# Mixers phase: window and selected attention values accumulated in transposed form, lifted to SBUF and turned back on the tensor engine, with a reordered step plan

A Trainium2 kernel in raw Bass, reviewed for correctness before it was run.

## The reference

~~~python
import numpy as np
import jax
import jax.numpy as jnp
from jax import lax
D_MODEL = 1024
BATCH = 1
SEQ = 2048
DEPTH = 1
HEAD_DIM = 64
RET_WIDTH = D_MODEL // 4
RET_HEADS = RET_WIDTH // HEAD_DIM
RET_CHUNK = 128
CONV_WIDTH = D_MODEL // 4
CONV_K = 3
NSA_WIDTH = D_MODEL // 2
NSA_HEADS = NSA_WIDTH // HEAD_DIM
NSA_KV_GROUPS = 2
NSA_HPG = NSA_HEADS // NSA_KV_GROUPS
NSA_KV_WIDTH = NSA_KV_GROUPS * HEAD_DIM
CMP_LEN = 32
CMP_STRIDE = 16
SLC_LEN = 64
SLC_TOPK = 8
SLC_QBLOCK = 32
WIN_LEN = 256
WIN_QBLOCK = 128
MIX_WIDTH = RET_WIDTH + CONV_WIDTH + NSA_WIDTH
D_FF = 4 * D_MODEL
XPOS_BASE = 10000.0
EPS = 1e-6
NEG_INF = -1e30
FORCE_BONUS = 1e4
IN_WIDTHS = (RET_WIDTH,) * 4 + (CONV_WIDTH,) * 3 + (NSA_WIDTH,) + (NSA_KV_WIDTH,) * 6 + (3 * NSA_HEADS,)
IN_WIDTH = sum(IN_WIDTHS)
kernel_name = 'hybrid_retnet_shortconv_nsa_block'
def rms_norm(x, gain=None):
    xf = x.astype(jnp.float32)
    y = xf * lax.rsqrt(jnp.mean(xf * xf, axis=-1, keepdims=True) + EPS)
    if gain is not None:
        y = y * gain.astype(jnp.float32)
    return y.astype(x.dtype)
def masked_softmax(scores, mask):
    s = jnp.where(mask, scores.astype(jnp.float32), NEG_INF)
    p = jnp.exp(s - jnp.max(s, axis=-1, keepdims=True)) * mask
    return p / jnp.maximum(jnp.sum(p, axis=-1, keepdims=True), 1e-30)
def xpos_rotate(x, cos, sin):
    x1 = x[..., 0::2]
    x2 = x[..., 1::2]
    rot = jnp.stack((-x2, x1), axis=-1).reshape(x.shape)
    return x * cos + rot * sin
def retention(q, k, v, g):
    b, s, _ = q.shape
    h, d, c = RET_HEADS, HEAD_DIM, RET_CHUNK
    n = s // c
    pos = jnp.arange(s, dtype=jnp.float32)
    inv_freq = 1.0 / (XPOS_BASE ** jnp.linspace(0.0, 1.0, d // 2, dtype=jnp.float32))
    ang = jnp.repeat(pos[:, None] * inv_freq[None, :], 2, axis=-1)[:, None, :]
    cos = jnp.cos(ang).astype(q.dtype)
    sin = jnp.sin(ang).astype(q.dtype)
    qh = xpos_rotate(q.reshape(b, s, h, d), cos, sin)
    kh = xpos_rotate(k.reshape(b, s, h, d), cos, sin) * (d ** -0.5)
    def to_chunks(t):
        return t.reshape(b, n, c, h, d).transpose(0, 3, 1, 2, 4)
    qc, kc, vc = to_chunks(qh), to_chunks(kh), to_chunks(v.reshape(b, s, h, d))
    log_gamma = jnp.log(1.0 - 2.0 ** (-5.0 - jnp.arange(h, dtype=jnp.float32)))
    idx = jnp.arange(c, dtype=jnp.float32)
    rel = idx[:, None] - idx[None, :]
    intra_decay = jnp.where(rel >= 0, jnp.exp(log_gamma[:, None, None] * jnp.maximum(rel, 0.0)), 0.0)
    scores = jnp.einsum('bhncd,bhnmd->bhncm', qc, kc) * intra_decay[:, None]
    intra = jnp.einsum('bhncm,bhnmd->bhncd', scores, vc)
    k_decay = jnp.exp(log_gamma[:, None] * (c - 1.0 - idx))[:, None, :, None]
    q_decay = jnp.exp(log_gamma[:, None] * (idx + 1.0))[:, None, :, None]
    chunk_decay = jnp.exp(log_gamma * c)[:, None, None]
    kv = jnp.einsum('bhncd,bhnce->nbhde', kc * k_decay, vc)
    def step(state, kv_n):
        return state * chunk_decay + kv_n, state
    _, prev = lax.scan(step, jnp.zeros(kv.shape[1:], kv.dtype), kv)
    cross = jnp.einsum('bhncd,nbhde->bhnce', qc * q_decay, prev)
    o = (intra + cross).transpose(0, 2, 3, 1, 4).reshape(b, s, h, d)
    o = rms_norm(o).reshape(b, s, h * d)
    return (jax.nn.silu(g) * o).astype(q.dtype)
def short_conv(b_gate, c_gate, h_in, conv_w):
    u = c_gate * h_in
    y = lax.conv_general_dilated(u, conv_w[:, None, :].astype(u.dtype), window_strides=(1,),
                                 padding=[(CONV_K - 1, 0)], dimension_numbers=('NWC', 'WIO', 'NWC'),
                                 feature_group_count=u.shape[-1])
    return b_gate * y
def nsa(q, k_c, v_c, k_s, v_s, k_w, v_w, gate_logits, q_gain, k_gain,
        pe_k, w1_k, w2_k, pe_v, w1_v, w2_v):
    b, s, _ = q.shape
    G, hpg, d = NSA_KV_GROUPS, NSA_HPG, HEAD_DIM
    qh = rms_norm(q.reshape(b, s, G, hpg, d), q_gain) * (d ** -0.5)
    qh = qh.transpose(0, 2, 3, 1, 4)
    t_pos = jnp.arange(s)
    def kv_heads(t):
        return t.reshape(b, s, G, d)
    n_cmp = (s - CMP_LEN) // CMP_STRIDE + 1
    win_idx = np.arange(n_cmp)[:, None] * CMP_STRIDE + np.arange(CMP_LEN)[None, :]
    def compress(t, pe, w1, w2):
        blocks = kv_heads(t)[:, win_idx] + pe[None, None, :, None, :]
        flat = blocks.transpose(0, 1, 3, 2, 4).reshape(b, n_cmp, G, CMP_LEN * d)
        return jax.nn.silu(flat @ w1) @ w2
    k_cmp = rms_norm(compress(k_c, pe_k, w1_k, w2_k), k_gain)
    v_cmp = compress(v_c, pe_v, w1_v, w2_v)
    cmp_end = jnp.arange(n_cmp) * CMP_STRIDE + CMP_LEN - 1
    cmp_mask = cmp_end[None, :] <= t_pos[:, None]
    p_cmp = masked_softmax(jnp.einsum('bghsd,bngd->bghsn', qh, k_cmp), cmp_mask)
    o_cmp = jnp.einsum('bghsn,bngd->bghsd', p_cmp.astype(v_cmp.dtype), v_cmp)
    n_slc = s // SLC_LEN
    n_sel = min(SLC_TOPK, n_slc)
    cs = np.arange(n_cmp)[:, None] * CMP_STRIDE
    ss = np.arange(n_slc)[None, :] * SLC_LEN
    overlap = np.clip(np.minimum(cs + CMP_LEN, ss + SLC_LEN) - np.maximum(cs, ss), 0, None)
    overlap = jnp.asarray(overlap.astype(np.float32) / CMP_LEN)
    imp = jnp.einsum('bghsn,nj->bgsj', p_cmp, overlap)
    t_blk = t_pos // SLC_LEN
    j = jnp.arange(n_slc)
    eligible = j[None, :] <= t_blk[:, None]
    forced = (j[None, :] == 0) | (j[None, :] == t_blk[:, None]) | (j[None, :] == t_blk[:, None] - 1)
    sel_score = jnp.where(eligible, imp + FORCE_BONUS * forced, -1.0)
    _, sel_idx = lax.top_k(sel_score, n_sel)
    ks_blk = rms_norm(kv_heads(k_s), k_gain).transpose(0, 2, 1, 3).reshape(b, G, n_slc, SLC_LEN, d)
    vs_blk = kv_heads(v_s).transpose(0, 2, 1, 3).reshape(b, G, n_slc, SLC_LEN, d)
    gather = jax.vmap(jax.vmap(lambda blocks, ix: blocks[ix]))
    nq = s // SLC_QBLOCK
    n_keys = n_sel * SLC_LEN
    q_sw = qh.reshape(b, G, hpg, nq, SLC_QBLOCK, d).transpose(3, 0, 1, 2, 4, 5)
    idx_sw = sel_idx.reshape(b, G, nq, SLC_QBLOCK, n_sel).transpose(2, 0, 1, 3, 4)
    def sel_block(args):
        q_b, idx_b, blk = args
        t = blk * SLC_QBLOCK + jnp.arange(SLC_QBLOCK)
        k_g = gather(ks_blk, idx_b).reshape(b, G, SLC_QBLOCK, n_keys, d)
        v_g = gather(vs_blk, idx_b).reshape(b, G, SLC_QBLOCK, n_keys, d)
        key_pos = (idx_b[..., None] * SLC_LEN + jnp.arange(SLC_LEN)).reshape(b, G, SLC_QBLOCK, n_keys)
        mask = (key_pos <= t[:, None])[:, :, None]
        p = masked_softmax(jnp.einsum('bghqd,bgqkd->bghqk', q_b, k_g), mask)
        return jnp.einsum('bghqk,bgqkd->bghqd', p.astype(v_g.dtype), v_g)
    o_slc = lax.map(sel_block, (q_sw, idx_sw, jnp.arange(nq)))
    o_slc = o_slc.transpose(1, 2, 3, 0, 4, 5).reshape(b, G, hpg, s, d)
    nb = s // WIN_QBLOCK
    nw = WIN_LEN // WIN_QBLOCK
    def band(t):
        tp = jnp.pad(t.transpose(0, 2, 1, 3), ((0, 0), (0, 0), (WIN_LEN, 0), (0, 0)))
        tp = tp.reshape(b, G, nb + nw, WIN_QBLOCK, d)
        return jnp.concatenate([tp[:, :, i:i + nb] for i in range(nw + 1)], axis=3)
    kw_band = band(rms_norm(kv_heads(k_w), k_gain))
    vw_band = band(kv_heads(v_w))
    q_win = qh.reshape(b, G, hpg, nb, WIN_QBLOCK, d)
    qpos = jnp.arange(nb)[:, None] * WIN_QBLOCK + jnp.arange(WIN_QBLOCK)[None, :]
    kpos = jnp.arange(nb)[:, None] * WIN_QBLOCK - WIN_LEN + jnp.arange((nw + 1) * WIN_QBLOCK)[None, :]
    kp = kpos[:, None, :]
    qp = qpos[:, :, None]
    win_mask = (kp <= qp) & (kp > qp - WIN_LEN) & (kp >= 0)
    p_win = masked_softmax(jnp.einsum('bghiqd,bgikd->bghiqk', q_win, kw_band), win_mask)
    o_win = jnp.einsum('bghiqk,bgikd->bghiqd', p_win.astype(vw_band.dtype), vw_band).reshape(b, G, hpg, s, d)
    gates = jax.nn.sigmoid(gate_logits.astype(jnp.float32)).reshape(b, s, NSA_HEADS, 3).astype(q.dtype)
    def to_bshd(o):
        return o.transpose(0, 3, 1, 2, 4).reshape(b, s, NSA_HEADS, d)
    o = (gates[..., 0:1] * to_bshd(o_cmp) + gates[..., 1:2] * to_bshd(o_slc)
         + gates[..., 2:3] * to_bshd(o_win))
    return o.reshape(b, s, NSA_WIDTH)
def setup_inputs(seed: int = 0) -> dict:
    key = jax.random.key(seed)
    ks = jax.random.split(key, 18)
    f32 = jnp.float32
    def nrm(k, shape, scale):
        return jax.random.normal(k, shape, f32) * scale
    return {
        'x': nrm(ks[0], (BATCH, SEQ, D_MODEL), 1.0),
        'norm_mix': 1.0 + nrm(ks[1], (DEPTH, D_MODEL), 0.05),
        'w_in': nrm(ks[2], (DEPTH, D_MODEL, IN_WIDTH), D_MODEL ** -0.5),
        'conv_w': nrm(ks[3], (DEPTH, CONV_K, CONV_WIDTH), CONV_K ** -0.5),
        'nsa_q_norm': 1.0 + nrm(ks[4], (DEPTH, HEAD_DIM), 0.05),
        'nsa_k_norm': 1.0 + nrm(ks[5], (DEPTH, HEAD_DIM), 0.05),
        'cmp_pe_k': nrm(ks[6], (DEPTH, CMP_LEN, HEAD_DIM), 0.1),
        'cmp_w1_k': nrm(ks[7], (DEPTH, CMP_LEN * HEAD_DIM, HEAD_DIM), (CMP_LEN * HEAD_DIM) ** -0.5),
        'cmp_w2_k': nrm(ks[8], (DEPTH, HEAD_DIM, HEAD_DIM), HEAD_DIM ** -0.5),
        'cmp_pe_v': nrm(ks[9], (DEPTH, CMP_LEN, HEAD_DIM), 0.1),
        'cmp_w1_v': nrm(ks[10], (DEPTH, CMP_LEN * HEAD_DIM, HEAD_DIM), (CMP_LEN * HEAD_DIM) ** -0.5),
        'cmp_w2_v': nrm(ks[11], (DEPTH, HEAD_DIM, HEAD_DIM), HEAD_DIM ** -0.5),
        'w_out': nrm(ks[12], (DEPTH, MIX_WIDTH, D_MODEL), MIX_WIDTH ** -0.5),
        'norm_mlp': 1.0 + nrm(ks[13], (DEPTH, D_MODEL), 0.05),
        'w_up': nrm(ks[14], (DEPTH, D_MODEL, D_FF), D_MODEL ** -0.5),
        'w_down': nrm(ks[15], (DEPTH, D_FF, D_MODEL), D_FF ** -0.5),
    }
def reference(x, norm_mix, w_in, conv_w, nsa_q_norm, nsa_k_norm, cmp_pe_k, cmp_w1_k, cmp_w2_k,
              cmp_pe_v, cmp_w1_v, cmp_w2_v, w_out, norm_mlp, w_up, w_down):
    split_points = [int(v) for v in np.cumsum(IN_WIDTHS)[:-1]]
    for l in range(DEPTH):
        h = rms_norm(x, norm_mix[l])
        z = jnp.einsum('bsd,de->bse', h, w_in[l])
        (r_q, r_k, r_v, r_g, c_b, c_c, c_h, n_q, n_kc, n_vc, n_ks, n_vs, n_kw, n_vw, n_g) = jnp.split(
            z, split_points, axis=-1)
        y_ret = retention(r_q, r_k, r_v, r_g)
        y_conv = short_conv(c_b, c_c, c_h, conv_w[l])
        y_nsa = nsa(n_q, n_kc, n_vc, n_ks, n_vs, n_kw, n_vw, n_g, nsa_q_norm[l], nsa_k_norm[l],
                    cmp_pe_k[l], cmp_w1_k[l], cmp_w2_k[l], cmp_pe_v[l], cmp_w1_v[l], cmp_w2_v[l])
        mixed = jnp.concatenate([y_ret, y_conv, y_nsa], axis=-1)
        x = x + jnp.einsum('bse,ed->bsd', mixed, w_out[l])
        h = rms_norm(x, norm_mlp[l])
        x = x + jnp.einsum('bsf,fd->bsd', jnp.square(jax.nn.relu(jnp.einsum('bsd,df->bsf', h, w_up[l]))), w_down[l])
    return x
_drawn_inputs = setup_inputs
def setup_inputs(seed=0):
    import zlib
    import numpy as np
    out = dict(_drawn_inputs(seed))
    spreads = {}
    factors = {'nsa_q_norm': 8.0, 'nsa_k_norm': 8.0, 'cmp_pe_k': 8.0, 'cmp_pe_v': 3.375}
    for name, (base, spread) in spreads.items():
        noise = np.random.default_rng([zlib.crc32(name.encode()), seed]).standard_normal(out[name].shape)
        drawn = base * np.exp(spread * noise) if base else spread * noise
        out[name] = jnp.asarray(drawn.astype(out[name].dtype))
    for name, factor in factors.items():
        out[name] = (out[name] * factor).astype(out[name].dtype)
    return out
~~~

## The kernel before

This version passed the check below.

Parts that the change does not touch are left out, as marked.

~~~python
from contextlib import ExitStack
import numpy as np
import concourse.bass as bass
from concourse import mybir
ALU = mybir.AluOpType
ACT = mybir.ActivationFunctionType
F32 = mybir.dt.float32
F32R = mybir.dt.float32r
BF16 = mybir.dt.bfloat16
AX_X = mybir.AxisListType.X
P = 128
BANK = 512
EPS = 1e-6
class Space:
    def __init__(self, nc, stack, phase):
        self.nc, self.stack, self.phase = nc, stack, phase
    def sb(self, name, shape, dt=F32):
        return self.stack.enter_context(self.nc.sbuf_tensor(f"{self.phase}_{name}", shape, dt))
    def ps(self, name, shape, dt=F32):
        return self.stack.enter_context(self.nc.psum_tensor(f"{self.phase}_{name}", shape, dt))
    def sem(self, name):
        return self.stack.enter_context(self.nc.semaphore(f"{self.phase}_{name}"))
    def sems(self, name, n):
        return [self.sem(f"{name}{i}") for i in range(n)]
def projection_phase(nc, x, norm_mix, w_in, identity, z):
    S, D = x.shape
    N = w_in.shape[1]
    KT = D // P
    HALVES = 2
    TT = S // P // HALVES
    NB = 9
    BW = N // NB
    RING = 3
    GB = D // BANK
    ZR = 4
    XR = 4
    assert HALVES == 2 and NB // RING == 3
    assert BW * NB == N and BW % 2 == 0 and NB % RING == 0 and TT % ZR == 0
    with ExitStack() as stack:
# ... lines 40 to 78 left out
        def _(sp):
            AHEAD = RING - 1
# ... lines 81 to 84 left out
            def store_z(n, half, col):
                for t in range(TT):
                    s = t % ZR
                    sp.wait_ge(copied, n * TT + (t + 1 + ZR))
                    sp.dma_start(z[(half * TT + t) * P:(half * TT + t + 1) * P, bass.ds(col, BW)],
                                 z_out[:, s, :]).then_inc(z_free[s], 16)
            sp.dma_start(ident[:, :], identity).then_inc(const_in, 16)
            sp.dma_start(gain[:, :], norm_mix.partition_broadcast(P)).then_inc(const_in, 16)
            for n in range(AHEAD):
# ... lines 94 to 109 left out
        def _(act):
            def split_hi(n, u, j):
                act.wait_ge(w_loaded[u], j * 16 + 16)
                act.wait_ge(product, (n + 1) * TT)
                nc.scalar.copy(w_hi[:, u, :, :], w_raw[:, u, :, :]).then_inc(w_hi_done, 1)
            def load_x(n):
                if n < HALVES * TT:
# ... lines 117 to 125 left out
            def high(n):
                act.wait_ge(transposed, n + 1)
                c = n % TT * P
                for g in range(GB):
                    copy = nc.scalar.copy(h_hi[:, 4 * g:4 * g + 4, c:c + P],
                                          tp[n % 2 * GB + g][:, :].rearrange("p (k c) -> p k c", c=P))
                copy.then_inc(hi_done, 1)
            act.sem_inc(product, RING * TT)
            for n in range(XR):
# ... lines 135 to 240 left out
        def _(pe):
# ... lines 242 to 264 left out
            for half in range(HALVES):
# ... lines 266 to 277 left out
                for t in range(TT):
                    multiply(first + NB - 1, (NB - 1) % RING, t)
                    if half == 0 and t >= 1:
                        transpose(TT + t - 1)
                if half == 0:
                    transpose(2 * TT - 1)
def chain(eng, done):
    count = [0]
    def link(instruction):
        count[0] += 1
        instruction.then_inc(done, 1)
        eng.wait_ge(done, count[0])
    return link
MASKED = -1e30
HEAD = 64
RET_HEADS = 4
GROUPS = 2
HPG = 4
NSA_HEADS = GROUPS * HPG
STRIDE, CMP_LEN, SLC_LEN, TOPK = 16, 32, 64, 8
RQ, RK, RV, RG = 0, 256, 512, 768
CB_, CC, CH = 1024, 1280, 1536
NQ = 1792
NKC, NVC, NKS, NVS, NKW, NVW = 2304, 2432, 2560, 2688, 2816, 2944
NG = 3072
WIN_TILES = 256 // P + 1
WR = WIN_TILES + 1
QR = 3
MAX_ROW = 96
BLOCK_ROWS = 64
class Constants:
    def __init__(self, m, S, conv_width):
        self.ident = m.sb("ident", [P, P])
        self.ident_bf = m.sb("ident_bf", [P, P], BF16)
        self.ones = m.sb("ones", [P, P], F32R)
        self.cmp_mask = m.sb("cmp_mask", [P, S], BF16)
        self.causal = m.sb("causal", [P, P], BF16)
        self.beyond = m.sb("beyond", [P, P], BF16)
        self.decay = m.sb("decay", [P, RET_HEADS, P])
        self.row_decay = m.sb("row_decay", [P, 3, RET_HEADS])
        self.conv_taps = m.sb("conv_taps", [P, 3, conv_width])
        self.q_gains = m.sb("q_gains", [P, HEAD])
        self.k_gains = m.sb("k_gains", [P, HEAD])
        self.kz = m.sb("kz", [P, RET_HEADS, P])
        self.zk = m.sb("zk", [P, RET_HEADS, P])
        self.qa_w = m.sb("qa_w", [P, QR, NSA_HEADS, P], F32R)
        self.qa_s = m.sb("qa_s", [P, QR, NSA_HEADS, P], F32R)
        self.ka_s = m.sb("ka_s", [P, GROUPS, S], F32R)
        self.ka_w = m.sb("ka_w", [P, GROUPS, WR * P], F32R)
        self.v_s = m.sb("v_s", [P, S // P, GROUPS, HEAD + 1])
        self.v_w = m.sb("v_w", [P, WR, GROUPS, HEAD + 1])
def compress_phase(nc, z, weights, conv_w, q_gain, k_gain, tables, consts, keys, values):
    S = z.shape[0]
    NT = S // P
    NBLK = S // SLC_LEN
    NW = (S - CMP_LEN) // STRIDE + 1
    KINDS = 2
    with ExitStack() as stack:
        m = Space(nc, stack, "cmp")
        ident = consts.ident
        block_rows = m.sb("block_rows", [P, S])
        kv = m.sb("kv", [P, NT, KINDS * P])
        kvT = m.sb("kvT", [P, KINDS, S])
# ... lines 341 to 355 left out
        pack = m.sb("pack", [P, GROUPS, P])
        banks = [m.ps(f"bank{i}", [P, BANK]) for i in range(7)]
        bias_ps = m.ps("bias_ps", [P, BANK])
        ident_in = m.sem("ident_in")
# ... lines 360 to 384 left out
        TOTAL = 16 * KINDS * 3 * GROUPS
        CONSTS = 8
        @block.sync
        def _(sp):
            sp.dma_start(ident[:, :], tables["identity"]).then_inc(ident_in, 16)
            sp.dma_start(kv[:, :, :], z[:, NKC:NKC + KINDS * P].rearrange("(t p) c -> p t c", p=P)).then_inc(kv_in, 16)
            sp.wait_ge(cleared, 1)
# ... lines 392 to 405 left out
            for g in range(GROUPS):
                sp.dma_start(values[:, g, HEAD:], tables["overlap"]).then_inc(overlap_in, 16)
            sp.wait_ge(overlap_in, 16 * GROUPS)
            sp.wait_ge(consts_in, 16 * CONSTS)
# ... lines 410 to 482 left out
        def _(act):
            for n in range(KINDS * NT // 4):
                act.wait_ge(transposed, n + 1)
                j, t0 = divmod(4 * n, NT)
                nc.scalar.copy(kvT[:, j, t0 * P:(t0 + 4) * P], banks[n % len(banks)][:, :]).then_inc(copied, 1)
            act.wait_ge(consts_in, 16 * CONSTS)
            for g in range(GROUPS):
# ... lines 490 to 500 left out
        def _(dve):
# ... lines 502 to 506 left out
            for j in range(KINDS):
                copy = nc.vector.tensor_copy(peT[:, j, :], bias_ps[:, j * P:j * P + CMP_LEN])
            copy.then_inc(pe_copied, 1)
            dve.wait_ge(bias_sum, 1)
            nc.vector.tensor_copy(bias[:, :], bias_ps[:, 2 * P:2 * P + KINDS]).then_inc(bias_set, 1)
# ... lines 512 to 519 left out
            out = banks[5][0:NW, 0:KINDS * GROUPS * HEAD].rearrange("p (j g d) -> p j g d", j=KINDS, g=GROUPS)
            nc.vector.tensor_copy(values[0:NW, :, 0:HEAD], out[:, 1, :, :])
            link(nc.vector.tensor_copy(kc[0:NW, :, :], out[:, 0, :, :]))
            link(nc.vector.memset(ssq[:, :], 1.0))
            link(nc.vector.tensor_tensor(sq[0:NW, :, :], kc[0:NW, :, :], kc[0:NW, :, :], ALU.mult))
            nc.vector.tensor_reduce(ssq[0:NW, :], sq[0:NW, :, :], AX_X, ALU.add).then_inc(squares, 1)
            dve.wait_ge(powered, 1)
            link(nc.vector.tensor_tensor(kc[0:NW, :, :], kc[0:NW, :, :],
                                         rstd[0:NW, :].unsqueeze(2).to_broadcast([NW, GROUPS, HEAD]), ALU.mult))
            link(nc.vector.tensor_tensor(kc[0:NW, :, :], kc[0:NW, :, :],
                                         gain[0:NW, :].unsqueeze(1).to_broadcast([NW, GROUPS, HEAD]), ALU.mult))
            nc.vector.tensor_copy(pack[0:NW, :, HEAD:], kc[0:NW, :, :])
            nc.vector.tensor_copy(pack[0:NW, :, 0:HEAD], kc[0:NW, :, :]).then_inc(packed, 1)
            dve.wait_ge(packT, 1)
            bank = banks[6][:, 0:GROUPS * P].rearrange("p (g n) -> p g n", g=GROUPS)
            link(nc.vector.tensor_copy(keys[:, :, :], bank))
CMP, SLC, WIN = 0, 1, 2
NBLKS = 32
VCOLS = {CMP: HEAD + NBLKS, WIN: HEAD + 1, SLC: HEAD + 1}
PIECES = ("squares", "fill qq", "sums", "read qq", "gates", "fill kz", "normalise k", "read kz",
          "normalise q", "high", "low", "fill scores", "read scores", "fill output", "read output", "fill k", "read k",
          "fill q0", "read q0", "fill q1", "read q1", "output sums")
FILLS = [piece[5:] for piece in PIECES if piece.startswith("fill")]
DVE_FILLS = ("scores", "output")
def merge(a, b):
    done_a = done_b = 0
    merged = []
    while done_a < len(a) or done_b < len(b):
        if done_b == len(b) or (done_a < len(a) and (2 * done_a + 1) * len(b) <= (2 * done_b + 1) * len(a)):
            merged.append(a[done_a])
            done_a += 1
        else:
            merged.append(b[done_b])
            done_b += 1
    return merged
class Plan:
    def __init__(self, tiles):
        units = tiles * GROUPS
        first = self.front(0) + self.select(0) + self.front(1) + self.selected_maxima(0)
        self.steps = self.prep(0) + merge(first, self.prep(1))
        for u in range(units):
            i, g = divmod(u, GROUPS)
            own = [("scores", u, SLC, 0)]
            for j in range(1, i + 1):
                own += [("scores", u, SLC, j), ("values", u, SLC, j - 1)]
            ahead = []
            if u + 2 < units:
                pieces = self.prep(i + 2) if i + 2 < tiles else []
                half = len(pieces) // GROUPS
                ahead = merge(self.front(u + 2), pieces[g * half:(g + 1) * half])
            self.steps += own[:1]
            if u + 1 < units:
                self.steps += self.select(u + 1)
                ahead = merge(self.selected_maxima(u + 1), ahead)
            if u >= 1:
                self.steps.append(("post", u - 1, SLC))
            self.steps += own[1:5] + merge(own[5:], ahead) + [("values", u, SLC, i)]
        self.steps.append(("post", units - 1, SLC))
        self.scores_n = {}
        self.maxima_n = {}
        self.probs_n = {}
        self.values_n = {}
        for s in self.steps:
            if s[0] == "row":
                self.scores_n[s[1], s[2], "row"] = len(self.scores_n)
            elif s[0] == "scores":
                self.scores_n[s[1:]] = len(self.scores_n)
                self.probs_n[s[1:]] = len(self.probs_n)
            elif s[0] == "maximum":
                self.maxima_n[s[1:]] = len(self.maxima_n)
            elif s[0] == "values":
                self.values_n[s[1:]] = len(self.values_n)
        self.probs_by = list(self.probs_n)
    @staticmethod
    def prep(i):
        return [("prep", i, piece) for piece in PIECES]
    @staticmethod
    def max_fills(u, branch):
        i = u // GROUPS
        if branch == SLC:
            return [(h, c) for h in range(HPG) for c in range(i // 4 + 1)]
        return [(h, 0) for h in range(HPG)]
    @staticmethod
    def key_tiles(u, branch):
        i = u // GROUPS
        return [0] if branch == CMP else range(max(0, i - WIN_TILES + 1) if branch == WIN else 0, i + 1)
    def selected_maxima(self, u):
        return [("maximum", u, SLC, fill) for fill in self.max_fills(u, SLC)] + [("row", u, SLC)]
    @staticmethod
    def select(u):
        return [("select", u), ("selected", u)]
    def front(self, u):
        steps = [("compressed", u)] + [("maximum", u, WIN, fill) for fill in self.max_fills(u, WIN)]
        steps.insert(3, ("weights", u))
        window = list(self.key_tiles(u, WIN))
        steps += [("scores", u, CMP, 0), ("row", u, WIN), ("values", u, CMP, 0), ("post", u, CMP),
                  ("scores", u, WIN, window[0])]
        for a, b in zip(window, window[1:]):
            steps += [("scores", u, WIN, b), ("values", u, WIN, a)]
        return steps + [("values", u, WIN, window[-1]), ("post", u, WIN)]
def mixers_phase(nc, z, tables, consts, cmp_k, cmp_v, mixed_out):
    S = z.shape[0]
    NT = S // P
    NBLK = S // SLC_LEN
    assert NBLK == NBLKS
    plan = Plan(NT)
    RW = RET_HEADS * HEAD
    CW = CC - CB_
    PR = 6
    SR = 4
    LOADS = 5
    with ExitStack() as stack:
        m = Space(nc, stack, "mix")
        ident, ident_bf, ones = consts.ident, consts.ident_bf, consts.ones
        cmp_mask, causal, beyond = consts.cmp_mask, consts.causal, consts.beyond
        decay, row_decay, conv_taps = consts.decay, consts.row_decay, consts.conv_taps
        q_gains, k_gains = consts.q_gains, consts.k_gains
        kz, zk, v_s, v_w = consts.kz, consts.zk, consts.v_s, consts.v_w
        qa_w, qa_s, ka_s, ka_w = consts.qa_w, consts.qa_s, consts.ka_s, consts.ka_w
        neg_half = m.sb("neg_half", [P, 16])
        zt = m.sb("z", [P, 2, z.shape[1]])
# ... lines 641 to 668 left out
        kb_s = m.sb("kb_s", [P, GROUPS, S], F32R)
        kb_w = m.sb("kb_w", [P, GROUPS, WR * P], F32R)
        probs = m.sb("probs", [P, PR, HPG * P])
        part_max = m.sb("part_max", [P, HPG, NT // 4])
        top = m.sb("top", [P, 3, HPG])
        neg_max = m.sb("neg_max", [P, 3, HPG])
        diag = {SLC: m.sb("diag_selected", [P, HPG, P], F32R), WIN: m.sb("diag_window", [P, HPG, P], F32R)}
        cmp_weights = m.sb("cmp_weights", [P, HPG, P])
        cmp_sum = m.sb("cmp_sum", [P, HPG])
        den = m.sb("den", [P, HPG])
        weight = m.sb("weight", [P, HPG])
        importance = m.sb("importance", [P, HPG, NBLK])
        sel_score = m.sb("sel_score", [P, NBLK])
        best = m.sb("best", [P, TOPK])
        chosen = m.sb("chosen", [P, NBLK])
        selection = m.sb("selection", [P, P])
        weighted = m.sb("weighted", [P, HPG, HEAD])
        score_ps = [m.ps(f"score{b}", [P, BANK]) for b in range(2)]
        maxima_ps = [m.ps(f"maxima{b}", [P, BANK]) for b in range(2)]
        selected_ps = [m.ps(f"selected{b}", [P, BANK]) for b in range(2)]
        front_ps = m.ps("front", [P, BANK])
        prep_ps = m.ps("prep", [P, BANK])
        cleared = m.sem("cleared")
        tile_in = m.sems("tile_in", 2)
        mixed_stored = m.sems("mixed_stored", QR)
        v_ready = m.sem("v_ready")
        rot_ready = m.sem("rot_ready")
        squared = m.sem("squared")
        exps_ready = m.sem("exps_ready")
        ssq_ready = m.sem("ssq_ready")
# ... lines 699 to 709 left out
        pool_mixed = m.sem("pool_mixed")
        compressed_sum = m.sem("compressed_sum")
        cmp_max_ready = m.sem("cmp_max_ready")
        cmp_weighted = m.sem("cmp_weighted")
        diag_ready = {SLC: m.sem("diag_selected_ready"), WIN: m.sem("diag_window_ready")}
        score_sum = m.sem("score_sum")
        score_read = m.sem("score_read")
        maxima_sum = m.sem("maxima_sum")
        maxima_read = m.sem("maxima_read")
        probs_used = m.sem("probs_used")
        front_read = m.sem("front_read")
        selected_read = m.sem("selected_read")
        sel_ready = m.sem("sel_ready")
        select_sum = m.sem("select_sum")
        rows_set = m.sem("rows_set")
        nsa_mixed = m.sem("nsa_mixed")
        dve_done = m.sem("dve_done")
        pool_done = m.sem("pool_done")
        block = stack.enter_context(nc.Block())
        def tile_loaded(eng, i):
            eng.wait_ge(tile_in[i % 2], 16 * LOADS * (i // 2 + 1))
        def fill_n(i, name):
            return len(FILLS) * i + FILLS.index(name)
        def prep_read(eng, i, name):
            mine, sem = (True, prep_read_dve) if name in DVE_FILLS else (False, prep_read_act)
            same = [f for f in FILLS if (f in DVE_FILLS) == mine]
            eng.wait_ge(sem, len(same) * i + same.index(name) + 1)
        def last_use(eng, u, branch):
            eng.wait_ge(probs_used, plan.values_n[u, branch, plan.key_tiles(u, branch)[-1]] + 1)
        @block.sync
        def _(sp):
# ... lines 741 to 832 left out
        def _(act):
            for step in plan.steps:
                kind, u = step[0], step[1]
                if kind == "prep":
# ... lines 837 to 854 left out
                    elif piece == "high":
# ... lines 856 to 858 left out
                        nc.scalar.copy(q_pack[:, :, 0:HEAD].bitcast(F32R), qn[:, :, :])
                        nc.scalar.copy(k_pack[:, :, HEAD:].bitcast(F32R), kn[:, :, :]).then_inc(high_ready, 1)
                    elif piece in ("read qq", "read kz"):
                        name = piece[5:]
# ... lines 863 to 866 left out
                    elif piece == "read k":
                        act.wait_ge(prep_sum, fill_n(i, "k") + 1)
                        if i >= WR:
                            last_use(act, GROUPS * (i - WR + WIN_TILES) - 1, WIN)
                        bank = prep_ps[:, :].rearrange("p (k g c) -> p k g c", k=2, g=GROUPS)
                        s, w = slice(i * P, (i + 1) * P), slice(i % WR * P, (i % WR + 1) * P)
                        nc.scalar.copy(kb_s[:, :, s], bank[:, 0, :, :])
                        nc.scalar.copy(kb_w[:, :, w], bank[:, 1, :, :])
                        nc.scalar.copy(ka_s[0:HEAD, :, s], bank[HEAD:, 0, :, :])
                        nc.scalar.copy(ka_w[0:HEAD, :, w], bank[HEAD:, 1, :, :]).then_inc(prep_read_act, 1)
                    elif piece in ("read q0", "read q1"):
                        name = piece[5:]
                        act.wait_ge(prep_sum, fill_n(i, name) + 1)
                        if i >= QR:
                            last_use(act, GROUPS * (i - QR) + GROUPS - 1, SLC)
                        bank = prep_ps[:, :].rearrange("p (h c) -> p h c", h=HPG)
                        g = FILLS.index(name) - FILLS.index("q0")
                        h = slice(g * HPG, (g + 1) * HPG)
                        nc.scalar.copy(qb[:, qr, h, :], bank)
                        nc.scalar.copy(qa_w[0:HEAD, qr, h, :], bank[0:HEAD, :, :])
                        nc.scalar.copy(qa_s[0:HEAD, qr, h, :], bank[0:HEAD, :, :]).then_inc(prep_read_act, 1)
                elif kind == "weights":
                    act.wait_ge(cmp_max_ready, u + 1)
                    if u >= 1:
                        act.wait_ge(score_sum, plan.scores_n[u - 1, CMP, 0] + 1)
                        act.wait_ge(front_read, 2 * u - 1)
                    for h in range(HPG):
                        exp = nc.scalar.activation(cmp_weights[:, h, :], front_ps[:, h * P:(h + 1) * P], ACT.Exp,
                                                   bias=neg_max[:, CMP, h:h + 1], accum_out=cmp_sum[:, h:h + 1])
                    exp.then_inc(cmp_weighted, 1)
                elif kind == "row":
                    branch = step[2]
                    n = plan.scores_n[u, branch, "row"]
                    qr, g = u // GROUPS % QR, u % GROUPS
                    q = qa_s if branch == SLC else qa_w
                    act.wait_ge(score_sum, n + 1)
                    nc.scalar.copy(q[MAX_ROW:MAX_ROW + 1, qr, g * HPG:(g + 1) * HPG, :],
                                   score_ps[n % 2][MAX_ROW:MAX_ROW + 1, :].rearrange("p (h c) -> p h c", h=HPG))\
                        .then_inc(score_read, 1)
                elif kind == "scores":
                    n, p = plan.scores_n[step[1:]], plan.probs_n[step[1:]]
                    act.wait_ge(score_sum, n + 1)
                    if p >= PR:
                        act.wait_ge(probs_used, plan.values_n[plan.probs_by[p - PR]] + 1)
                    if step[2] == CMP:
                        ins = nc.scalar.copy(probs[:, p % PR, :], score_ps[n % 2][:, :])
                    else:
                        ins = nc.scalar.activation(probs[:, p % PR, :], score_ps[n % 2][:, :], ACT.Exp)
                    ins.then_inc(score_read, 1)
        @block.vector
        def _(dve):
            link = chain(dve, dve_done)
            dve.wait_ge(cleared, 1)
            def bc(ap, n):
                return ap.unsqueeze(2).to_broadcast([P, ap.shape[1], n])
            def maxima_done(u, branch):
                link(nc.vector.tensor_scalar(neg_max[:, branch, :], top[:, branch, :], MASKED / 10, -1.0,
                                             ALU.max, ALU.mult))
                if u >= 1:
                    dve.wait_ge(score_sum, plan.scores_n[u - 1, branch, "row"] + 1)
                nc.vector.tensor_tensor(diag[branch][:, :, :], ident[:, :].unsqueeze(1).to_broadcast([P, HPG, P]),
                                        bc(neg_max[:, branch, :], P), ALU.mult).then_inc(diag_ready[branch], 1)
            for step in plan.steps:
                kind, u = step[0], step[1]
                if kind == "prep":
# ... lines 932 to 976 left out
                    elif piece == "read output":
                        dve.wait_ge(prep_sum, fill_n(i, "output") + 1)
                        bank = prep_ps[:, :].rearrange("p (two h d) -> p two h d", two=2, h=RET_HEADS)
                        if i >= 1:
                            dve.wait_ge(prep_read_dve, 2 * i)
                            dve.wait_ge(pool_mixed, i)
                        nc.vector.tensor_copy(o_ret[:, :, :], bank[:, 0, :, :]).then_inc(o_ready, 1)
                        link(nc.vector.tensor_tensor(state[:, :, :], state[:, :, :], bc(row_decay[:, 2, :], HEAD),
                                                     ALU.mult))
# ... lines 986 to 990 left out
                elif kind == "compressed":
                    dve.wait_ge(compressed_sum, u + 1)
                    link(nc.vector.tensor_reduce(top[:, CMP, :], front_ps[:, :].rearrange("p (h n) -> p h n", h=HPG),
                                                 AX_X, ALU.max))
                    if u >= 1:
                        dve.wait_ge(cmp_weighted, u)
                    nc.vector.tensor_scalar(neg_max[:, CMP, :], top[:, CMP, :], MASKED / 10, -1.0,
                                            ALU.max, ALU.mult).then_inc(cmp_max_ready, 1)
                elif kind == "maximum":
                    branch, (h, c) = step[2:]
                    i = u // GROUPS
                    n = plan.maxima_n[u, branch, (h, c)]
                    bank = maxima_ps[n % 2]
                    dve.wait_ge(maxima_sum, n + 1)
                    keys = (len(plan.key_tiles(u, branch)) if branch == WIN else min(4, i + 1 - 4 * c)) * P
                    dst = top[:, WIN, h:h + 1] if branch == WIN else part_max[:, h, c:c + 1]
                    nc.vector.tensor_reduce(dst, bank[:, 0:keys], AX_X, ALU.max).then_inc(maxima_read, 1)
                    if (h, c) == plan.max_fills(u, branch)[-1]:
                        dve.wait_ge(maxima_read, n + 1)
                        if branch == SLC:
                            link(nc.vector.tensor_reduce(top[:, SLC, :], part_max[:, :, 0:c + 1], AX_X, ALU.max))
                        maxima_done(u, branch)
                elif kind == "selected":
                    qr, g = u // GROUPS % QR, u % GROUPS
                    dve.wait_ge(select_sum, u + 1)
                    nc.vector.tensor_copy(qa_s[64:64 + NBLK, qr, g * HPG:(g + 1) * HPG, :],
                                          front_ps[64:64 + NBLK, BANK - P:].unsqueeze(1)
                                          .to_broadcast([NBLK, HPG, P])).then_inc(rows_set, 1)
                elif kind == "post":
                    branch = step[2]
                    i, g = divmod(u, GROUPS)
                    qr = i % QR
                    last_use(dve, u, branch)
                    out = (selected_ps[u % 2] if branch == SLC else front_ps)[:, 0:HPG * VCOLS[branch]]\
                        .rearrange("p (h c) -> p h c", h=HPG)
                    dst = mixed[:, qr, 2 * RW + g * HPG * HEAD:2 * RW + (g + 1) * HPG * HEAD]\
                        .rearrange("p (h d) -> p h d", h=HPG)
                    gate = gates[:, qr, :].rearrange("p (h c) -> p h c", c=3)[:, g * HPG:(g + 1) * HPG, branch]
                    if branch == CMP:
                        dve.wait_ge(cmp_weighted, u + 1)
                        link(nc.vector.tensor_scalar(den[:, :], cmp_sum[:, :], 1e-30, None, ALU.max))
                        link(nc.vector.reciprocal(den[:, :], den[:, :]))
                        link(nc.vector.tensor_tensor(importance[:, :, :], out[:, :, HEAD:],
                                                     bc(den[:, :], NBLK), ALU.mult))
                        link(nc.vector.tensor_tensor(weight[:, :], den[:, :], gate, ALU.mult))
                        if i >= QR and g == 0:
                            dve.wait_ge(mixed_stored[qr], 16 * (i // QR))
                        nc.vector.tensor_tensor(dst, out[:, :, 0:HEAD], bc(weight[:, :], HEAD), ALU.mult)\
# ... lines 1039 to 1052 left out
                        dve.wait_ge(sel_ready, u + 1)
                    else:
                        read, count = (selected_read, u + 1) if branch == SLC else (front_read, 2 * u + 2)
                        link(nc.vector.tensor_scalar(den[:, :], out[:, :, HEAD], 1e-30, None, ALU.max))
# ... lines 1057 to 1068 left out
        def _(pe):
            pe.wait_ge(cleared, 1)
            for step in plan.steps:
# ... lines 1072 to 1148 left out
                elif kind == "select":
                    pe.wait_ge(sel_ready, u + 1)
                    pe.wait_ge(front_read, 2 * u + 2)
                    nc.tensor.transpose(front_ps[:, BANK - P:], selection[:, :], ident[:, :]).then_inc(select_sum, 1)
                elif kind == "row":
                    branch = step[2]
# ... lines 1155 to 1158 left out
                    nc.tensor.matmul(score_ps[n % 2][:, :], ones[:, :], diag[branch][:, :, :],
                                     start=True, stop=True).then_inc(score_sum, 1)
                elif kind == "scores":
                    branch, j = step[2:]
# ... lines 1163 to 1173 left out
                    heads = slice(g * HPG, (g + 1) * HPG)
                    if branch == WIN:
                        ka, kb, cols, qa = ka_w, kb_w, slice(j % WR * P, (j % WR + 1) * P), qa_w
                        mask = {i: causal[:, :], i - 2: beyond[:, :]}.get(j)
                    else:
                        ka, kb, cols, qa = ka_s, kb_s, slice(j * P, (j + 1) * P), qa_s
                        mask = causal[:, :] if j == i else None
                    nc.tensor.matmul(bank[:, :], ka[0:MAX_ROW + 1, g, cols], qa[0:MAX_ROW + 1, qr, heads, :],
                                     start=True, stop=False)
                    mm = nc.tensor.matmul(bank[:, :], kb[:, g, cols], qb[:, qr, heads, :], start=False,
                                          stop=mask is None)
                    if mask is not None:
                        mm = nc.tensor.matmul(bank[:, :], ident_bf[:, :], mask.unsqueeze(1).to_broadcast([P, HPG, P]),
                                              start=False, stop=True)
                    mm.then_inc(score_sum, 1)
                elif kind == "values":
                    branch, j = step[2:]
                    n, p = plan.scores_n[u, branch, j], plan.probs_n[u, branch, j]
                    tiles = plan.key_tiles(u, branch)
                    pe.wait_ge(score_read, n + 1)
                    if j == tiles[0]:
                        if branch == SLC and u >= 2:
                            pe.wait_ge(selected_read, u - 1)
                        elif branch == CMP:
                            pe.wait_ge(cmp_weighted, u + 1)
                        elif branch == WIN:
                            pe.wait_ge(front_read, 2 * u + 1)
                    if branch != CMP:
                        pe.wait_ge(v_ready, 2 * (j + 1))
                    v = {CMP: cmp_v[:, g, :], WIN: v_w[:, j % WR, g, :], SLC: v_s[:, j, g, :]}[branch]
                    out = (selected_ps[u % 2] if branch == SLC else front_ps)[:, 0:HPG * VCOLS[branch]]\
                        .rearrange("p (h c) -> p h c", h=HPG)
                    for h in range(HPG):
                        mm = nc.tensor.matmul(out[:, h, :], probs[:, p % PR, h * P:(h + 1) * P], v,
                                              start=j == tiles[0] and h == 0, stop=j == tiles[-1],
                                              skip_group_check=True)
                    mm.then_inc(probs_used, 1)
def output_phase(nc, mixed, x, w_out, identity, x2):
    S, D = x.shape
    M = mixed.shape[1]
    KT = M // P
    NT = S // P
    CB = D // BANK
    GB = M // BANK
    with ExitStack() as stack:
        m = Space(nc, stack, "out")
        ident = m.sb("ident", [P, P])
        w_raw = m.sb("w_raw", [P, KT, D])
        w_hi = m.sb("w_hi", [P, KT, D], F32R)
# ... lines 1223 to 1244 left out
        def _(sp):
            def load_w(k):
                sp.dma_start(w_raw[:, k, :], w_out[k * P:(k + 1) * P, :]).then_inc(w_loaded[k], 16)
            sp.dma_start(ident[:, :], identity).then_inc(ident_in, 16)
            for k in range(2):
                load_w(k)
# ... lines 1251 to 1275 left out
        def _(act):
            def weights_high(k):
                act.wait_ge(w_loaded[k], 16)
                nc.scalar.copy(w_hi[:, k, :], w_raw[:, k, :]).then_inc(w_hi_done, 1)
            act.sem_inc(hi_done, 2)
            def high(i, b):
                act.wait_ge(transposed, i + (b + 3))
                act.wait_ge(product, i + (b + 1))
                for q in range(GB):
                    copy = nc.scalar.copy(t_hi[:, b, 4 * q:4 * q + 4, :],
                                          tp[b * GB + q][:, :].rearrange("p (k c) -> p k c", c=P))
                copy.then_inc(hi_done, 1)
            def store(i, b):
                act.wait_ge(added, i + (b + 3))
# ... lines 1290 to 1375 left out
def mlp_phase(nc, x2, norm_mlp, w_up, w_down, identity, out):
    S, D = x2.shape
    FF = w_up.shape[1]
    KT = D // P
    T = BANK
    TT = T // P
    GROUPS = S // T
    FB = 2 * P
    FT = FB // P
    NB = FF // FB
    CB = D // BANK
    GB = D // BANK
    SUMS = TT * CB
    AR = 4
    with ExitStack() as stack:
# ... lines 1391 to 1443 left out
        def _(sp):
# ... lines 1445 to 1453 left out
            AHEAD = 3
            sp.dma_start(ident[:, :], identity).then_inc(const_in, 16)
            sp.dma_start(gain[:, :], norm_mlp.partition_broadcast(P)).then_inc(const_in, 16)
            for b in range(2):
# ... lines 1458 to 1514 left out
        def _(act):
            def split_up(n, b):
                act.wait_ge(up_loaded, n * 16 + 16)
                act.wait_ge(up_sum, (n + 1) * FT)
                nc.scalar.copy(up_hi[:, b, :, :], up_raw[:, :, :]).then_inc(up_hi_done, 1)
            def split_down(n, b):
                act.wait_ge(dn_loaded, n * 16 + 16)
                act.wait_ge(dn_sum, (n + 1) * SUMS)
                nc.scalar.copy(dn_hi[:, b, :, :], dn_raw[:, :, :]).then_inc(dn_hi_done, 1)
            def relu_and_hi(n, b):
                for t in range(FT):
# ... lines 1526 to 1529 left out
                for t in range(FT):
                    k = n * FT + t
                    act.wait_ge(f_done, k + 3)
                    if t == 0:
                        act.wait_ge(dn_sum, (n + 1) * SUMS)
                    nc.scalar.copy(f_hi[:, b, t, :], f[:, t % 2, :]).then_inc(f_hi_done, 1)
            act.sem_inc(up_sum, 2 * FT)
            act.sem_inc(dn_sum, 2 * SUMS)
# ... lines 1538 to 1544 left out
            def high(g, t):
                act.wait_ge(transposed, g * TT + t + 1)
                for q in range(GB):
                    copy = nc.scalar.copy(h_hi[:, 4 * q:4 * q + 4, t * P:(t + 1) * P],
                                          tp[q][:, :].rearrange("p (k c) -> p k c", c=P))
                copy.then_inc(hi_done, 1)
            square(0)
            split_up(0, 0)
# ... lines 1553 to 1718 left out
def build_layer(nc, a, out):
    _, S, D = a["x"].shape
    N = a["w_in"].shape[2]
    x = a["x"][0]
    z = nc.dram_tensor("z_scratch", (S, N), F32, kind="Internal").ap()
    mixed = nc.dram_tensor("mixed_scratch", (S, a["w_out"].shape[1]), F32, kind="Internal").ap()
    x2 = nc.dram_tensor("x2_scratch", (S, D), F32, kind="Internal").ap()
# ... lines 1726 to 1738 left out
def kernel(**inputs):
# ... lines 1740 to 1745 left out
    aps = {name: nc.dram_tensor(f"in_{name}", a.shape, mybir.dt.from_np(a.dtype), kind="ExternalInput").ap()
           for name, a in arrays.items()}
    out = nc.dram_tensor("result", arrays["x"].shape, F32, kind="ExternalOutput").ap()
# ... lines 1749 to 1752 left out
~~~

## The change

For the window and selected branches, the value product now keeps V as the stationary operand and streams all four heads' probabilities in one 512-column matmul. This replaces four matmuls that each loaded a 128-column probability block. The accumulated [66, 512] result is copied to SBUF by the scalar engine ("lift") and transposed back per head on the tensor engine ("turn"), so the vector engine's "post" code keeps its layout. The plan moves the last selected value product and its lift into the interleaved stretch, and the probability ring drops from six slots to five to make room for the two lifted buffers.

~~~diff
--- before.py
+++ after.py
@@ -303,8 +303,9 @@
 WIN_TILES = 256 // P + 1
 WR = WIN_TILES + 1
 QR = 3
 MAX_ROW = 96
+VROWS = HEAD + 2
 BLOCK_ROWS = 64
 class Constants:
     def __init__(self, m, S, conv_width):
         self.ident = m.sb("ident", [P, P])
@@ -323,10 +324,10 @@
         self.qa_w = m.sb("qa_w", [P, QR, NSA_HEADS, P], F32R)
         self.qa_s = m.sb("qa_s", [P, QR, NSA_HEADS, P], F32R)
         self.ka_s = m.sb("ka_s", [P, GROUPS, S], F32R)
         self.ka_w = m.sb("ka_w", [P, GROUPS, WR * P], F32R)
-        self.v_s = m.sb("v_s", [P, S // P, GROUPS, HEAD + 1])
-        self.v_w = m.sb("v_w", [P, WR, GROUPS, HEAD + 1])
+        self.v_s = m.sb("v_s", [P, S // P, GROUPS, VROWS])
+        self.v_w = m.sb("v_w", [P, WR, GROUPS, VROWS])
 def compress_phase(nc, z, weights, conv_w, q_gain, k_gain, tables, consts, keys, values):
     S = z.shape[0]
     NT = S // P
     NBLK = S // SLC_LEN
@@ -534,9 +535,9 @@
             bank = banks[6][:, 0:GROUPS * P].rearrange("p (g n) -> p g n", g=GROUPS)
             link(nc.vector.tensor_copy(keys[:, :, :], bank))
 CMP, SLC, WIN = 0, 1, 2
 NBLKS = 32
-VCOLS = {CMP: HEAD + NBLKS, WIN: HEAD + 1, SLC: HEAD + 1}
+VCOLS = {CMP: HEAD + NBLKS, WIN: VROWS, SLC: VROWS}
 PIECES = ("squares", "fill qq", "sums", "read qq", "gates", "fill kz", "normalise k", "read kz",
           "normalise q", "high", "low", "fill scores", "read scores", "fill output", "read output", "fill k", "read k",
           "fill q0", "read q0", "fill q1", "read q1", "output sums")
 FILLS = [piece[5:] for piece in PIECES if piece.startswith("fill")]
@@ -567,15 +568,17 @@
                 pieces = self.prep(i + 2) if i + 2 < tiles else []
                 half = len(pieces) // GROUPS
                 ahead = merge(self.front(u + 2), pieces[g * half:(g + 1) * half])
             self.steps += own[:1]
+            if u >= 1:
+                self.steps.append(("turn", u - 1, SLC))
             if u + 1 < units:
                 self.steps += self.select(u + 1)
                 ahead = merge(self.selected_maxima(u + 1), ahead)
             if u >= 1:
                 self.steps.append(("post", u - 1, SLC))
-            self.steps += own[1:5] + merge(own[5:], ahead) + [("values", u, SLC, i)]
-        self.steps.append(("post", units - 1, SLC))
+            self.steps += own[1:5] + merge(own[5:] + [("values", u, SLC, i), ("lift", u, SLC)], ahead)
+        self.steps += [("turn", units - 1, SLC), ("post", units - 1, SLC)]
         self.scores_n = {}
         self.maxima_n = {}
         self.probs_n = {}
         self.values_n = {}
@@ -615,18 +618,18 @@
         steps += [("scores", u, CMP, 0), ("row", u, WIN), ("values", u, CMP, 0), ("post", u, CMP),
                   ("scores", u, WIN, window[0])]
         for a, b in zip(window, window[1:]):
             steps += [("scores", u, WIN, b), ("values", u, WIN, a)]
-        return steps + [("values", u, WIN, window[-1]), ("post", u, WIN)]
+        return steps + [("values", u, WIN, window[-1]), ("lift", u, WIN), ("turn", u, WIN), ("post", u, WIN)]
 def mixers_phase(nc, z, tables, consts, cmp_k, cmp_v, mixed_out):
     S = z.shape[0]
     NT = S // P
     NBLK = S // SLC_LEN
     assert NBLK == NBLKS
     plan = Plan(NT)
     RW = RET_HEADS * HEAD
     CW = CC - CB_
-    PR = 6
+    PR = 5
     SR = 4
     LOADS = 5
     with ExitStack() as stack:
         m = Space(nc, stack, "mix")
@@ -682,8 +685,9 @@
         best = m.sb("best", [P, TOPK])
         chosen = m.sb("chosen", [P, NBLK])
         selection = m.sb("selection", [P, P])
         weighted = m.sb("weighted", [P, HPG, HEAD])
+        lifted = {SLC: m.sb("lifted_selected", [P, HPG * P]), WIN: m.sb("lifted_window", [P, HPG * P])}
         score_ps = [m.ps(f"score{b}", [P, BANK]) for b in range(2)]
         maxima_ps = [m.ps(f"maxima{b}", [P, BANK]) for b in range(2)]
         selected_ps = [m.ps(f"selected{b}", [P, BANK]) for b in range(2)]
         front_ps = m.ps("front", [P, BANK])
@@ -718,8 +722,10 @@
         maxima_read = m.sem("maxima_read")
         probs_used = m.sem("probs_used")
         front_read = m.sem("front_read")
         selected_read = m.sem("selected_read")
+        lift_done = {SLC: m.sem("lift_selected_done"), WIN: m.sem("lift_window_done")}
+        turn_sum = {SLC: m.sem("turn_selected_sum"), WIN: m.sem("turn_window_sum")}
         sel_ready = m.sem("sel_ready")
         select_sum = m.sem("select_sum")
         rows_set = m.sem("rows_set")
         nsa_mixed = m.sem("nsa_mixed")
@@ -893,8 +899,15 @@
                     for h in range(HPG):
                         exp = nc.scalar.activation(cmp_weights[:, h, :], front_ps[:, h * P:(h + 1) * P], ACT.Exp,
                                                    bias=neg_max[:, CMP, h:h + 1], accum_out=cmp_sum[:, h:h + 1])
                     exp.then_inc(cmp_weighted, 1)
+                elif kind == "lift":
+                    branch = step[2]
+                    last_use(act, u, branch)
+                    if u >= 1:
+                        act.wait_ge(turn_sum[branch], u)
+                    bank = selected_ps[u % 2] if branch == SLC else front_ps
+                    nc.scalar.copy(lifted[branch][0:VROWS, :], bank[0:VROWS, :]).then_inc(lift_done[branch], 1)
                 elif kind == "row":
                     branch = step[2]
                     n = plan.scores_n[u, branch, "row"]
                     qr, g = u // GROUPS % QR, u % GROUPS
@@ -1019,9 +1032,12 @@
                 elif kind == "post":
                     branch = step[2]
                     i, g = divmod(u, GROUPS)
                     qr = i % QR
-                    last_use(dve, u, branch)
+                    if branch == CMP:
+                        last_use(dve, u, branch)
+                    else:
+                        dve.wait_ge(turn_sum[branch], u + 1)
                     out = (selected_ps[u % 2] if branch == SLC else front_ps)[:, 0:HPG * VCOLS[branch]]\
                         .rearrange("p (h c) -> p h c", h=HPG)
                     dst = mixed[:, qr, 2 * RW + g * HPG * HEAD:2 * RW + (g + 1) * HPG * HEAD]\
                         .rearrange("p (h d) -> p h d", h=HPG)
@@ -1200,15 +1216,27 @@
                             pe.wait_ge(front_read, 2 * u + 1)
                     if branch != CMP:
                         pe.wait_ge(v_ready, 2 * (j + 1))
                     v = {CMP: cmp_v[:, g, :], WIN: v_w[:, j % WR, g, :], SLC: v_s[:, j, g, :]}[branch]
-                    out = (selected_ps[u % 2] if branch == SLC else front_ps)[:, 0:HPG * VCOLS[branch]]\
-                        .rearrange("p (h c) -> p h c", h=HPG)
+                    if branch == CMP:
+                        out = front_ps[:, 0:HPG * VCOLS[CMP]].rearrange("p (h c) -> p h c", h=HPG)
+                        for h in range(HPG):
+                            mm = nc.tensor.matmul(out[:, h, :], probs[:, p % PR, h * P:(h + 1) * P], v,
+                                                  start=h == 0, stop=True, skip_group_check=True)
+                    else:
+                        bank = selected_ps[u % 2] if branch == SLC else front_ps
+                        mm = nc.tensor.matmul(bank[0:VROWS, :], v, probs[:, p % PR, :],
+                                              start=j == tiles[0], stop=j == tiles[-1])
+                    mm.then_inc(probs_used, 1)
+                elif kind == "turn":
+                    branch = step[2]
+                    pe.wait_ge(lift_done[branch], u + 1)
+                    bank = selected_ps[u % 2] if branch == SLC else front_ps
                     for h in range(HPG):
-                        mm = nc.tensor.matmul(out[:, h, :], probs[:, p % PR, h * P:(h + 1) * P], v,
-                                              start=j == tiles[0] and h == 0, stop=j == tiles[-1],
-                                              skip_group_check=True)
-                    mm.then_inc(probs_used, 1)
+                        mm = nc.tensor.transpose(bank[:, h * VROWS:(h + 1) * VROWS],
+                                                 lifted[branch][0:VROWS, h * P:(h + 1) * P],
+                                                 ident[0:VROWS, 0:VROWS])
+                    mm.then_inc(turn_sum[branch], 1)
 def output_phase(nc, mixed, x, w_out, identity, x2):
     S, D = x.shape
     M = mixed.shape[1]
     KT = M // P
~~~

## The check

The check is the build for the chip, then a run in the instruction-level simulator with its race detector on. The run must end, and the outputs must be finite and agree with the reference within bounds. The ways it can end:

A. it passes
B. a data race: two accesses to the same memory (SBUF, PSUM or DRAM) that nothing orders, a PSUM bank conflict among them
C. a semaphore race: a wait that different increments can meet, or an increment or clear that is not ordered with a wait and can change what the wait sees
D. deadlock or hang: instructions wait on each other for ever, whether the build finds the cycle, the simulator stops, or the run times out
E. NaN or inf turns up in an output or on the way
F. wrong values: finite, but they differ from the reference by more than the check allows
G. a read of memory that was never written or still holds another tile's data, or an access out of bounds
H. the build refuses the kernel: no space, an operand or instruction that the hardware rules do not allow, or a check of the builder such as low-precision accumulation
I. the chip stops the program with an error

## The review, before the run

**Shapes.** `matmul(bank[0:VROWS, :], v, probs[:, p % PR, :])` takes K=128, M=66, N=512, which fills exactly one bank. The transpose reads `lifted[branch][0:VROWS, h * P:(h + 1) * P]`, [66, 128], with a 66×66 identity, and writes [128, 66] at `h * VROWS`. Four heads end at column 264. `post` reads the same stride through `VCOLS`, with the denominator at column `HEAD`. Operands, output and identity are all F32.

**Accumulation bits.** Each branch now has one group per bank, with `start=j==tiles[0]` and `stop=j==tiles[-1]`, and nothing else writes that bank in between. The four transposes each clear bits but not data, as the Trainium skill's PSUM page says, and nothing accumulates afterwards. The projection and output phases already pack four transposed blocks per bank. CMP keeps its old `start=h == 0` scheme.

**`front_ps`.** WIN values now cover columns 384–511, which `select` also uses.
- `select(u)` waits `front_read >= 2u+2`, which is after `post(u, WIN)`.
- `compressed` scores already fill all 512 columns between a `selected` read and the next WIN values, so that ordering had to exist before.
- The first WIN product waits `front_read >= 2u+1`, so the CMP post has finished on all partitions, including 66–127, which the turn later writes.

**`selected_ps`.** The first product of u waits `selected_read >= u-1`, so `post(u-2)` has released the same parity. `turn(u-1)` and the products of u use opposite parities.

**`lifted` and the new semaphores.**
- `lift` waits `last_use(act, u, branch)`, and for u>=1 also `turn_sum >= u`.
- `turn` waits `lift_done >= u+1`.
- `post` waits `turn_sum >= u+1`.
- Each semaphore has one incrementing engine and one increment per unit and branch. The last transpose carries the increment, and matmuls finish in order.
- `turn_sum` follows every value matmul on that engine, so replacing `last_use` in `post` loses no ordering.

**Deadlock.** The scalar, vector and tensor engines walk one step list, so each new wait must name an earlier step. WIN runs lift, turn, post in that order. SLC has `lift(u)` in unit u's merged part, and `turn(u)` after `scores(u+1, SLC, 0)`, before `post(u)`. `lift(u)` needs `turn(u-1)`, which sits near the start of unit u. The last unit gets its own turn and post. All are satisfied.

**Ring of five.** Reuse requires `values(p)` to precede `scores(p+5)`.
- At u=28–29, 26 selected steps merge with 36 ahead steps (19 front, 17 maxima).
- From WIN score 1 to its value is three front steps, about 5.7 ahead steps and about 4 selected steps. That gives two or three selected scores plus one window score, so about p+4.
- There a selected score waits across about 4.2 ahead steps, fewer than four entries.
- For i=0 the value comes a quarter into the ahead list.
- A small overshoot would still have the two-bank score slack.

**Key, query and V reuse.** `last_use` refers to `values_n`, recomputed from the new order. The final selected value moves earlier, never later.

**Numerics.** The products stay F32, and the turn is an identity transpose of the kind used elsewhere. The CMP and top-k path is untouched, so block selection cannot flip.

**Least trust: column 65 of `v_s` and `v_w`.** The diff adds this column without touching its initialisation, which is not shown. A fill written as `HEAD:` covers both extra columns. A fill of `HEAD` alone leaves column 65 unwritten, and the value product reads it. The file's usual form is `HEAD:`, as in `values[:, g, HEAD:]`, and the unchanged fill beside a deliberate 66 suggests it fits.

**Space.** The two lifted buffers add 4096 B per partition, the ring returns 2048 B, and V adds 160 B, a net 2208 B. A rough tally of the visible buffers plus a guess for the hidden ones lands near 200 KiB. The Trainium skill's SBUF page gives about 208 KiB usable. It is tight, but the ring cut looks sized for this. Four more semaphores are harmless.

Chances: A 82%, B 3%, C 1%, D 3%, E 2%, F 2%, G 3%, H 4%, I 0%.
Forecast: A

## The result

The version passed the check. It also gave the right result on a Trainium2 chip.

## Which parts matter

Each of these was run through the same check:

- the change without its part at lines 1023 to 1210 (from `last_use(dve, u, branch)`) of the kernel before: failed with a data race ("PsumBankConflict: PSUM bank conflict (core 0): DVE READ(mix_front) and the earlier Activation READ(mix_front) both use PSUM bank 6, partitions 0-31, and nothing orders them: the earlier instruction is Activation instruction #128 and engine DVE is only synchronized with Activation instructions through #127. Two engines may not access one 2048-byte PSUM bank within the same 32-partition quadrant at the same time, reads included and whether or not their bytes overlap (here partitions 0-65 on Activation and 0-127 on DVE): the bank is one single-ported RAM pe")

## Why

**Lift against post.** This is the place the evidence decides. The scalar engine's lift and the vector engine's `post` both read the same bank, `front_ps` or `selected_ps[u % 2]`. Under the old wait in `post`, both could start once the last value product has raised `probs_used`.

In the full change the lift waits by `last_use(act, u, branch)` and raises `lift_done`. The turn waits `pe.wait_ge(lift_done[branch], u + 1)`, and `post` waits `dve.wait_ge(turn_sum[branch], u + 1)`. The bank therefore passes from tensor engine to scalar engine, back to tensor engine, then to vector engine.

The run without the part at lines 1023 to 1210 puts back both the old wait in `post` and the old products, and it has no turn. The lift stays. That run failed with "DVE READ(mix_front) and the earlier Activation READ(mix_front)", with partitions 0-65 on one side and 0-127 on the other. Two reads alone were enough to conflict. Since that run removed several things at once, it does not isolate the wait in `post`.

**Turn over its own source bank.** The transposes overwrite the bank that held the products. `lift_done` orders the lift's read before that write. All of `bank[0:VROWS, :]` is written by the 512-column product before the lift reads it. The four transposes write columns 0 to 263 on all 128 partitions, the range `post` addresses through `VCOLS`. A `VCOLS` left at 65 would have shifted heads 1 to 3 by one to three columns (not run).

**Reuse of `lifted` and of the banks.** `act.wait_ge(turn_sum[branch], u)` holds the next lift until the previous transposes have read the buffer. The last transpose carries the increment, and matmuls complete in order. From unit 2 on, the first product into `selected_ps` still waits `selected_read` at u - 1, and WIN still waits `front_read` at 2u + 1. The `turn_sum` wait in the lift restates an order that is already there: `turn(u - 1)` precedes the last value product of u on the tensor engine, and the lift waits for that product by `last_use` (a version without the `turn_sum` wait is not run).

**Counts.** There are 16 tiles and 2 groups, so 32 units. The loop adds SLC turns for units 0 to 30, and the final line adds unit 31, which makes 32. The SLC lifts also number 32, one per unit, and each WIN front has one lift and one turn. Without `("turn", units - 1, SLC)` the last `post` would wait for 32 with only 31 raised (not run).

**Step order.** `lift(u, SLC)` stands directly after the last SLC value product in its own list, and `merge` keeps each list's order. `turn(u - 1, SLC)` stands after the first SLC score of unit u and before `lift(u, SLC)`. Each new wait names an earlier step.

**Ring of five.** The scalar engine reuses a slot only after `probs_used` covers `plan.values_n[plan.probs_by[p - PR]]`. Slot safety is therefore enforced, and a ring too short would stall instead of corrupt. The check ended, so five is enough for this plan. How close four comes is not run.

**Accumulation.** The window and selected branches now each have one group per bank, started by `start=j == tiles[0]`. The later transposes overwrite and nothing adds to them.

**Not settled.** The fill of the new column 65 of `v_s` and `v_w` is not visible. The pass shows that whatever stands there did no harm. The total SBUF use is not shown; the build accepted a net growth of about 2208 bytes per partition.

## On a chip

A pass on one simulated timing leaves real engine timing open, and the Trainium skill's PSUM page says that two engines in one bank and quadrant raise an error on the chip and can return wrong data, reads against reads included. Here the version also gave the right result on a Trainium2 chip, and the semaphore chain in the code orders those accesses whatever the timing. No run at other inputs is shown.

## The review in hindsight

The forecast was right. The step that decided it was the semaphore chain: "`turn` waits `lift_done >= u+1`" and "`post` waits `turn_sum >= u+1`", with one increment per unit and branch.

One point was right but could have gone further. The review says that replacing `last_use` in `post` "loses no ordering". The stronger fact is that the new scalar-engine read of the bank makes `last_use` alone insufficient, because lift and `post` would then share one trigger. The run with a part left out failed with exactly that pair of reads.

Two closures rested on lines that are not shown: column 65 on the file's usual slice form, and the space on a rough tally. Both were labelled as uncertain. The ring count took its step counts from the plan, estimated the interleaving by averages, and agrees with the outcome.

## What to carry to other kernels

When a change adds a new reader of a PSUM bank on another engine, look for every older reader of that bank and check that something orders the two, even if both only read. A wait on the producer that both readers share gives no order between them. Where a result is copied out and written back into the same bank, follow the whole chain of hand-overs and count the increments through to the last unit.
